# A change to a kernel

A Trainium2 kernel in Tile for eight cores. Each change is traced through the code before it is run; then its result is given, and at the end why.

## The inputs

From the reference program:

~~~python
D_MODEL = 1024
BATCH = 1
SEQ = 256
DEPTH = 2
HEAD_DIM = 64
RMS_EPS = 1e-6
ROPE_THETA = 10000.0
Q_BLOCK = 128
N_BRANCHES = 3
BRANCH_WIDTH = 512
SSM_WIDTH = BRANCH_WIDTH
SSM_GROUP = 16
SSM_GROUPS = SSM_WIDTH // SSM_GROUP
SSM_STATE = 64
DT_MIN = 0.001
DT_MAX = 0.1
NSA_HEADS = 8
NSA_KV_HEADS = 2
NSA_GROUP = NSA_HEADS // NSA_KV_HEADS
NSA_WIDTH = NSA_HEADS * HEAD_DIM
NSA_KV_COLS = 3 * 2 * NSA_KV_HEADS * HEAD_DIM
NSA_GATE_COLS = 3 * NSA_HEADS
CMP_LEN = 32
CMP_STRIDE = 16
CMP_HIDDEN = 128
SEL_LEN = 64
SEL_TOPK = 16
WINDOW = 512
FORCE_BONUS = 1e6
SB_HEADS = 8
SB_WIDTH = SB_HEADS * HEAD_DIM
D_FF = 2816
CONV_WIDTH = 3
IN_WIDTH = SSM_WIDTH + NSA_WIDTH + NSA_KV_COLS + NSA_GATE_COLS + 3 * SB_WIDTH + N_BRANCHES * D_MODEL
kernel_name = "hybrid_s5_nsa_stickbreak_gated_merge"
~~~

The reference program's inputs, by name, type and shape, before any split over the cores:

~~~text
x: bfloat16 [1, 256, 1024]
norm_mix: bfloat16 [2, 1024]
w_in: bfloat16 [2, 1024, 6424]
ssm_lam_re: bfloat16 [2, 32, 64]
ssm_lam_im: bfloat16 [2, 32, 64]
ssm_log_step: bfloat16 [2, 32]
ssm_b_re: bfloat16 [2, 32, 64, 16]
ssm_b_im: bfloat16 [2, 32, 64, 16]
ssm_c_re: bfloat16 [2, 32, 16, 64]
ssm_c_im: bfloat16 [2, 32, 16, 64]
ssm_d: bfloat16 [2, 32, 16]
ssm_w_glu: bfloat16 [2, 512, 512]
cmp_w1_k: bfloat16 [2, 32, 64, 128]
cmp_w2_k: bfloat16 [2, 128, 64]
cmp_pos_k: bfloat16 [2, 32, 64]
cmp_w1_v: bfloat16 [2, 32, 64, 128]
cmp_w2_v: bfloat16 [2, 128, 64]
cmp_pos_v: bfloat16 [2, 32, 64]
w_branch: bfloat16 [2, 3, 512, 1024]
w_out: bfloat16 [2, 1024, 1024]
norm_ffn: bfloat16 [2, 1024]
ffn_w_up: bfloat16 [2, 1024, 5632]
ffn_conv_w: bfloat16 [2, 3, 5632]
ffn_conv_b: bfloat16 [2, 5632]
ffn_w_down: bfloat16 [2, 2816, 1024]
norm_final: bfloat16 [1024]
~~~

## The kernel

This version passes the check below. Parts that the changes do not touch are left out, as marked.

~~~python
import math
import numpy as np
import concourse.bass as bass
from concourse import mybir
F32 = mybir.dt.float32
BF = mybir.dt.bfloat16
ALU = mybir.AluOpType
AF = mybir.ActivationFunctionType
AX = mybir.AxisListType
MESH = ("core_a", "core_b", "hbm")
GROUPS = [list(range(8))]
L = 2
NEG = -1e30
GC = 0.7978845608028654
KEEP = {"BX", "cy", "K", "cc", "ss", "us", "md"}
ALIAS = {"tc": "big"}
FPIECE = (128, 128, 96)
def input_shard_spec():
    return {
        "ssm_lam_re": (None, MESH, None),
        "ssm_lam_im": (None, MESH, None),
        "ssm_log_step": (None, MESH),
# ... lines 23 to 52 left out
    mult = np.concatenate([np.arange(9), 8 * np.arange(32)]).astype(np.float32)
    mult = np.broadcast_to(mult[None, :], (128, 41))
# ... lines 55 to 58 left out
def kernel(tc, ins, outs):
    nc = tc.nc
    out = outs[0]
    SP, ACT, DVE, POOL, PE = nc.sync, nc.scalar, nc.vector, nc.gpsimd, nc.tensor
# ... lines 63 to 70 left out
    ):
        def T(shape, dt, name):
            return sb.tile(shape, dt, name=name)
        def TL(shape, dt, name, l):
            if name in KEEP:
                return sb.tile(shape, dt, name=f"{name}_{l}")
            return sb.tile(shape, dt, tag=ALIAS.get(name, name), name=f"{name}_{l}")
        def PS(name, dt=F32):
            return psp.tile([128, 512 if dt == F32 else 1024], dt, tag="ps", name=name)
        def TMP(shape, dt, name):
            return tmp.tile(shape, dt, tag=name, name=name)
        def load(t, src, **kw):
            return SP.dma_start(out=t, in_=src, **kw)
        def aload(t, src, **kw):
            return ACT.dma_start(out=t, in_=src, **kw)
        def mm(o, lhsT, rhs, start, stop, **kw):
            PE.matmul(o, lhsT=lhsT, rhs=rhs, start=start, stop=stop, **kw)
        def warm(n, dep):
            p = PS("warm")
            for _ in range(n):
                PE.matmul(p[:, 0:256], lhsT=dep[:, 0:128], rhs=dep[:, 0:256], start=True, stop=True)
        def act(o, i, f, **kw):
            ACT.activation(o, i, f, **kw)
        def bc(ap, shape):
            return ap.to_broadcast(shape)
        e = {}
# ... lines 97 to 106 left out
        E = [e, e]
# ... lines 108 to 110 left out
        pid = SP.partition_id()
        kvh = pid // 4
# ... lines 113 to 116 left out
        dcol = T([64, 2], BF, "dcol")
        def load_c():
            for g in range(2):
                src = ins["ssm_log_step"].rearrange("l (h g) -> g (l h)", g=2)[g:g + 1, :]
                load(lst[64 * g:64 * g + 64, :], bc(src, [64, 4]), allow_slow_non_contiguous=True)
            load(lam[:, 0, :], ins["ssm_lam_re"].rearrange("l (h g) p -> (g p) (l h)", g=2), allow_slow_non_contiguous=True)
            load(lam[:, 1, :], ins["ssm_lam_im"].rearrange("l (h g) p -> (g p) (l h)", g=2), allow_slow_non_contiguous=True)
            for ri, nm in enumerate(("re", "im")):
                load(braw[:, ri], ins["ssm_b_" + nm].rearrange("l (h g) p j -> (g p) (l h) j", g=2))
            for ri, nm in enumerate(("re", "im")):
                for l in range(L):
                    src = ins["ssm_c_" + nm][l].rearrange("g i p -> (g i) p").unsqueeze(1)
                    load(craw[:, l, ri], bc(src, [64, 2, 64]))
            load(dcol[:], ins["ssm_d"].rearrange("l g i -> (g i) l"), allow_slow_non_contiguous=True)
        cst = T([128, c1np.shape[1]], BF, "cst")
        xs = e["xf"][:].rearrange("p a b -> p (a b)").bitcast(BF)[:, 0:2048].rearrange("p (t c) -> p t c", t=2)
        for t in range(2):
            aload(xs[:, t, :], ins["x"][0, t * 128:(t + 1) * 128, :])
        aload(cst[:], c1d[:, :])
        ident, swapm = cst[:, 0:128], cst[:, 128:256]
        maskS, maskZ, maskC = cst[:, 256:384], cst[:, 384:512], cst[:, 512:544]
        gmix0 = T([128, 8], BF, "gmix0")
        aload(gmix0[:], ins["norm_mix"][0].rearrange("(p k) -> p k", p=128))
        tab = T([128, c2np.shape[1]], F32, "tab")
        aload(tab[:], c2d[:, :])
        cosT, sinT = tab[:, 0:256], tab[:, 256:512]
        multT, validT = tab[:, 512:553], tab[:, 553:555]
        xo = T([128, 2, 128], BF, "xo")
        load(xo[:], ins["x"][0][:, bass.ds(pid * 128, 128)].rearrange("(t p) c -> p t c", p=128))
        W = [{}, {}]
        def after(tile_ap, gate):
            if gate is not None:
                POOL.tensor_copy(tile_ap, gate)
        def dup_in(l):
            for t in ("u", "q"):
                (POOL if l else DVE).tensor_copy(W[l][t][:, :, 64:128], W[l][t][:, :, 0:64])
        def load_in(l, gate=None):
            w = W[l]
            win = ins["w_in"][l].rearrange("(p k) c -> p k c", p=128)
            w["u"] = TL([128, 8, 128], BF, "wu", l)
            w["kv"] = TL([128, 8, 128], BF, "wkv", l)
            w["q"] = TL([128, 8, 128], BF, "wq", l)
            w["k12"] = TL([128, 8, 128], BF, "wk12", l)
            w["sb"] = TL([128, 8, 128], BF, "wsb", l)
            w["vg"] = TL([128, 8, 195], BF, "wvg", l)
            for t in ("u", "kv", "q", "k12", "sb"):
                after(w[t][0:1, 0, 0:128:64], None if gate is None else gate[0:1, 0:2])
            after(w["vg"][0:1, 0, 0:195:64], None if gate is None else gate[0:1, 0:4])
            def wload(dst, col):
                load(dst, win[:, :, bass.ds(col, dst.shape[2])])
            wload(w["u"][:, :, 0:64], pid * 64)
            for i in range(2):
                wload(w["kv"][:, :, 64 * i:64 * i + 64], kvh * 64 + 1024 + 128 * i)
            wload(w["q"][:, :, 0:64], pid * 64 + 512)
            if l == 0:
                dup_in(0)
                load_c()
            for i in range(2):
                wload(w["k12"][:, :, 64 * i:64 * i + 64], kvh * 64 + 1280 + 256 * i)
            for i in range(2):
                wload(w["sb"][:, :, 64 * i:64 * i + 64], pid * 64 + 1816 + 512 * i)
            for i in range(2):
                wload(w["vg"][:, :, 64 * i:64 * i + 64], kvh * 64 + 1408 + 256 * i)
            wload(w["vg"][:, :, 128:192], pid * 64 + 2840)
            load(w["vg"][:, :, 192:195], win[:, :, bass.ds(pid * 3 + 1792, 3)], allow_slow_non_contiguous=True)
        def load_cmp(l, gate=None):
            w = W[l]
            w["pos"] = TL([32, 128], BF, "pos", l)
            w["w1"] = TL([128, 32, 128], BF, "wcmp", l)
            w["w2"] = TL([128, 2, 64], BF, "w2c", l)
            after(w["w1"][:, 0, 0:1], None if gate is None else gate[:, 0:1])
            for i, nm in enumerate(("k", "v")):
                load(w["pos"][:, 64 * i:64 * i + 64], ins["cmp_pos_" + nm][l])
                load(w["w1"][64 * i:64 * i + 64], ins["cmp_w1_" + nm][l].rearrange("l d e -> d l e"))
                load(w["w2"][:, i, :], ins["cmp_w2_" + nm][l])
            w["glu"] = TL([128, 4, 64], BF, "glu", l)
            load(w["glu"][:], ins["ssm_w_glu"][l].rearrange("(p k) d -> p k d", p=128))
        def load_mg(l, gate=None):
            w = W[l]
            win = ins["w_in"][l].rearrange("(p k) c -> p k c", p=128)
            w["mg"] = TL([128, 8, 3, 128], BF, "wmg", l)
            after(w["mg"][0:1, 0, :, 0:1], gate)
            for i in range(3):
                load(w["mg"][:, :, i, :], win[:, :, bass.ds(pid * 128 + 3352 + 1024 * i, 128)])
        def load_mid(l, gate=None):
            w = W[l]
            w["br"] = TL([128, 3, 4, 128], BF, "wbr", l)
            after(w["br"][0:1, :, 0, 0:1], gate)
            load(w["br"][:], ins["w_branch"][l].rearrange("n (p k) d -> p n k d", p=128))
            w["out"] = TL([128, 8, 128], BF, "wout", l)
            load(w["out"][:], ins["w_out"][l].rearrange("(p k) d -> p k d", p=128))
        def load_up(l, gate=None):
            w = W[l]
            w["up"] = TL([128, 8, 2, 352], BF, "wup", l)
            after(w["up"][0:1, 0, :, 0:1], None if gate is None else gate[:, 0:2])
            w["crow"] = TL([4, 2, 352], BF, "crow", l)
            w["brow"] = TL([1, 2, 352], BF, "brow", l)
            for i in range(2):
                load(w["crow"][0:3, i, :], ins["ffn_conv_w"][l][:, bass.ds(pid * 352 + 2816 * i, 352)])
                load(w["crow"][3:4, i, :], ins["ffn_conv_b"][l:l + 1, bass.ds(pid * 352 + 2816 * i, 352)])
                load(w["brow"][0:1, i, :], ins["ffn_conv_b"][l:l + 1, bass.ds(pid * 352 + 2816 * i, 352)])
            wu = ins["ffn_w_up"][l].rearrange("(p k) c -> p k c", p=128)
            for i in range(2):
                load(w["up"][:, :, i, :], wu[:, :, bass.ds(pid * 352 + 2816 * i, 352)])
        def load_down(l, gate=None):
            w = W[l]
            w["down"] = TL([128, 3, 8, 128], BF, "wdn", l)
            after(w["down"][:, :, 0, 0:1], gate)
            wd = ins["ffn_w_down"][l].rearrange("(r x) d -> r x d", r=8)
            for j, n in enumerate(FPIECE):
                a = n // 8
                for r in range(8):
                    load(w["down"][a * r:a * r + a, j], wd[r, 128 * j:128 * j + n, :].rearrange("(a b) d -> a b d", b=8))
        load_in(0)
        load_cmp(0)
        load_mg(0)
        load_mid(0)
        load_up(0)
        gcol = T([128, 3], BF, "gcol")
        for l in range(L):
            load(gcol[:, l:l + 1], ins["norm_ffn"][l].rearrange("(p o) -> p o", o=1))
        load(gcol[:, 2:3], ins["norm_mix"][1, bass.ds(pid * 128, 128)].rearrange("(p o) -> p o", o=1))
        gc32 = T([128, 3, 2], F32, "gc32")
        gfin = T([128, 128], BF, "gfin")
        load(gfin[:], bc(ins["norm_final"].rearrange("(o c) -> o c", o=1), [128, 128]))
        onesF = T([128, 128], F32, "onesF")
        DVE.memset(onesF[:], 1.0)
        onesB = T([128, 256], BF, "onesB")
        DVE.memset(onesB[:], 1.0)
        nhalf = T([128, 2], F32, "nhalf")
        POOL.memset(nhalf[:], -0.5)
# ... lines 248 to 259 left out
            def reduce_turns(dst, src, shape, name):
                k = T(shape, F32, name)
                DVE.tensor_scalar(k[:], src, big, big, ALU.add, ALU.subtract)
                DVE.tensor_tensor(dst, src, k[:], ALU.subtract)
# ... lines 264 to 279 left out
        def ssm_mid(pre):
# ... lines 281 to 289 left out
            TT = DVE.tensor_tensor
# ... lines 291 to 314 left out
        def ssm_c():
            cts = []
            for l in range(L):
# ... lines 318 to 321 left out
                for ri, sgn in ((0, 1.0), (1, -1.0)):
                    for g in range(2):
                        P = slice(64 * g, 64 * g + 64)
# ... lines 325 to 328 left out
        def ssm_tables(l, pre, cts, beng, ceng, mgate=None, tgate=None, bgate=None, cgate=None):
# ... lines 330 to 351 left out
            for g in range(2):
                P = slice(64 * g, 64 * g + 64)
# ... lines 354 to 376 left out
            for g in range(2):
                P = slice(64 * g, 64 * g + 64)
# ... lines 379 to 403 left out
        def conv_tables(l):
            w = W[l]
            cp = PS(f"convp{l}", BF)
            wc = TL([128, 3, 2, 4], F32, f"wc", l)
            dg = TL([128, 2, 3, 3, 128], BF, f"dg", l)
            for j, n in enumerate(FPIECE):
                for i in range(2):
                    o = (j * 2 + i) * 4
                    PE.transpose(cp[0:n, o:o + 4], w["crow"][:, i, 128 * j:128 * j + n], ident[0:4, 0:4])
            flat = "p a b c -> p (a b c)"
            DVE.tensor_copy(wc[:, 0:2].rearrange(flat), cp[:, 0:16])
            DVE.tensor_copy(wc[0:96, 2:3].rearrange(flat), cp[0:96, 16:24])
            for j, n in enumerate(FPIECE):
                for i in range(2):
                    for k in range(3):
                        if k == 0 or j == 2:
                            act(dg[0:n, i, j, k, 0:n], ident[0:n, 0:n], AF.Copy, scale=wc[0:n, j, i, k:k + 1])
                        else:
                            DVE.tensor_scalar(dg[0:n, i, j, k, 0:n], ident[0:n, 0:n], wc[0:n, j, i, k:k + 1], None, ALU.mult)
            return dg
        def pos_bias(l):
            w = W[l]
            pp = PS(f"posp{l}", BF)
            pt = TL([128, 32], BF, f"post", l)
            PE.transpose(pp[:, 0:32], w["pos"][:], ident[0:32, 0:32])
            DVE.tensor_copy(pt[:], pp[:, 0:32])
            b = TL([128, 2], F32, f"posbias", l)
            for i in range(2):
                R = slice(64 * i, 64 * i + 64)
                pb = PS(f"posb{l}{i}")
                for m in range(32):
                    mm(pb[:, 0:1], w["w1"][R, m, :], pt[R, m:m + 1], m == 0, m == 31)
                DVE.tensor_copy(b[:, i:i + 1], pb[:, 0:1])
            return b
        def rstd_from(sscol, tag):
            ms = T([128, 2], F32, "ms" + tag)
            DVE.tensor_scalar(ms[:], sscol, 1.0 / 1024, 1e-6, ALU.mult, ALU.add)
            r = T([128, 2], F32, "rstd" + tag)
            POOL.tensor_tensor(r[:], ms[:], nhalf[:], ALU.pow)
            return r
        def rstd_bcast(r, tag):
            dg = TMP([128, 2, 128], F32, "rdiag")
            DVE.tensor_tensor(dg[:], bc(identF[:].unsqueeze(1), [128, 2, 128]), bc(r[:].unsqueeze(2), [128, 2, 128]), ALU.mult)
            p = PS("rbp" + tag)
            mm(p[:, 0:256], onesF[:], dg[:].rearrange("p a b -> p (a b)"), True, True)
            rb = TMP([128, 256], F32, "rb")
            act(rb[:], p[:, 0:256], AF.Copy)
            return rb
        def ss_from_rows(rows, tag):
            p = PS("ssc" + tag)
            for i in range(2):
                mm(p[:, i:i + 1], rows[:, 128 * i:128 * i + 128], onesF[0:8, 0:1], True, True)
            return p[:, 0:2]
        UB = [[T([128, 258], BF, f"ub{j}{i}") for i in range(2)] for j in range(3)]
        for row in UB:
            for ub in row:
                POOL.memset(ub[:, 0:2], 0.0)
# ... lines 461 to 464 left out
        xg = sb.tile([128, 8, 256], BF, tag="wdn", name="xg0")
        xgl = sb.tile([128, 8, 256], BF, tag="gy", name="xgl0")
# ... lines 467 to 475 left out
        junk = sb.tile([128, 1024], BF, tag="big", name="junk")
# ... lines 477 to 484 left out
        with tc.collective(replica_groups=GROUPS, shared_outs=shared, sems=24) as cc:
            sem_i = [0]
            def bcast(dst, src, pattern, **kw):
                s = cc.sems[sem_i[0]]
                sem_i[0] += 1
                inc = cc.remote_dma_broadcast_einops(dst, src, remote_sem=s, repeat=pattern, sizes=kw or None)
                cc.wait_inc(s, inc, acquire=[dst])
            PB = [None, None]
            xin = {"own": xown, "hi": xg, "lo": xgl}
            st = {}
            def layer(l):
                w, e = W[l], E[l]
                xown, xg, xgl = xin["own"], xin["hi"], xin["lo"]
                def proj(lhs, name, fine=False):
                    p = PS(name)
                    for k in range(8):
                        mm(p[:, 0:256], lhs(k), xg[:, k, :], k == 0, k == 7 and not fine)
                    for k in range(8 if fine else 0):
                        mm(p[:, 0:256], lhs(k), xgl[:, k, :], False, k == 7)
                    return p
                def wcol(n):
                    return lambda k: w[n][:, k, :]
                def values(t):
                    pv = PS(f"pv{l}{t}")
                    for k in range(8):
                        mm(pv[:, 0:195], xg[:, k, 128 * t:128 * t + 128], w["vg"][:, k, :], k == 0, k == 7)
                    return pv
                def raw_of(p, scale, n=128):
                    raw = TMP([128, 256], F32, "roperaw")
                    act(raw[0:n], p[0:n, 0:256], AF.Copy, scale=scale)
                    return raw
# ... lines 516 to 525 left out
                def split(x32, name):
                    hi = TL([128, 256], BF, name + "h", l)
                    lo = TL([128, 256], BF, name + "l", l)
                    ACT.copy(hi[:], x32[:])
                    DVE.tensor_tensor(lo[:], x32[:], hi[:], ALU.subtract)
                    return hi, lo
                flat3 = "p a b -> p (a b)"
                flat4 = "p a b c -> p (a b c)"
                def evac_u(pu):
                    u2 = TL([128, 256], BF, f"u2", l)
                    u2v = u2[:].rearrange("p (c t) -> p c t", t=8)
                    puv = pu[:, 0:256].rearrange("p (c t) -> p c t", t=8)
                    rbv = rb[:].rearrange("p (c t) -> p c t", t=8)
                    POOL.memset(u2v[64:128, :, 0:1], 0.0)
                    DVE.tensor_tensor(u2[0:64, :], pu[0:64, 0:256], rb[0:64, :], ALU.mult)
                    DVE.tensor_tensor(u2v[64:128, :, 1:8], puv[64:128, :, 0:7], rbv[64:128, :, 0:7], ALU.mult)
                    return u2v
                def v2(t):
                    return t[:].rearrange("p r h c -> p r (h c)")
                def chunk_states(s, u2v):
                    xst = PS(f"xst{l}")
                    for i in range(4):
                        ri, h = i // 2, i % 2
                        for m in range(4):
                            mm(xst[:, 32 * i:32 * i + 32], s["BX"][:, h, ri, m, :], u2v[:, :, 7 - 2 * m], m == 0, m == 3)
                    xv = xst[:, 0:128].rearrange("p (r f) -> p r f", r=2)
                    ga = TL([128, 2, 2, 32], F32, f"ga", l)
                    gb = TL([128, 2, 2, 32], F32, f"gb", l)
                    DVE.tensor_tensor(v2(ga), xv, v2(s["cc"]), ALU.mult)
                    for ri in range(2):
                        DVE.tensor_tensor(v2(gb)[:, ri], xv[:, 1 - ri], v2(s["ss"])[:, ri], ALU.mult)
                    DVE.tensor_tensor(v2(ga), v2(ga), v2(gb), ALU.add)
                    gs = TL([128, 2, 2, 32], F32, f"gs", l)
                    DVE.tensor_tensor_scan(gs[:].rearrange(flat4), s["md"][:].rearrange(flat4), ga[:].rearrange(flat4), 0.0, ALU.mult, ALU.add)
                    DVE.tensor_tensor(v2(ga), v2(gs), v2(s["cc"]), ALU.mult)
                    for ri in range(2):
                        DVE.tensor_tensor(v2(gb)[:, ri], v2(gs)[:, 1 - ri], v2(s["us"])[:, ri], ALU.mult)
                    H = TL([128, 2, 2, 32], BF, f"H", l)
                    DVE.tensor_tensor(v2(H), v2(ga), v2(gb), ALU.add)
                    return H
                def ssm_out(s, u2v, H):
                    py = PS(f"py{l}")
                    pyv = py[0:64, 0:256].rearrange("p (c t) -> p c t", t=8)
                    for m in range(4):
                        mm(pyv[:, :, 2 * m:8], s["K"][:, m, :], u2v[:, :, 0:8 - 2 * m], m == 0, False)
                    for t in range(8):
                        for i in range(4):
                            ri, h = i // 2, i % 2
                            mm(pyv[:, 1:32, t], s["CY"][:, ri, h, t + 1, :], H[:, ri, h, 0:31], False, t == 7 and i == 3)
                    yq = TL([64, 256], F32, f"yq", l)
                    act(yq[:], py[0:64, 0:256], AF.Square)
                    DVE.tensor_scalar(yq[:], yq[:], 0.044715, 1.0, ALU.mult, ALU.add)
                    DVE.tensor_tensor(yq[:], py[0:64, 0:256], yq[:], ALU.mult)
                    act(yq[:], yq[:], AF.Tanh, scale=GC)
                    y2 = TL([64, 256], BF, f"y2", l)
                    DVE.scalar_tensor_tensor(y2[:], yq[:], 1.0, py[0:64, 0:256], ALU.add, ALU.mult)
                    bcast(e["y"][:], y2[:], "R (a b) f -> S (R a) b f", b=4)
                    y4 = TL([64, 256], BF, f"y4", l)
                    act(y4[:], y2[:], AF.Copy, scale=0.25)
                    return y4
                def evac_values(pvs):
                    for t, pv in enumerate(pvs):
                        act(v12[:, t].rearrange(flat3), pv[:, 0:128], AF.Copy, scale=r[:, t:t + 1])
                        act(vsb[:, t], pv[:, 128:192], AF.Copy, scale=r[:, t:t + 1])
                        act(gt[:, t], pv[:, 192:195], AF.Tanh, scale=rh[:, t:t + 1])
                    DVE.tensor_scalar(gt[:], gt[:], 0.5, 0.5, ALU.mult, ALU.add)
                    for t in range(2):
                        DVE.tensor_scalar(gt[:, t, 0:1], gt[:, t, 0:1], validT[:, t:t + 1], None, ALU.mult)
                hx = TL([128, 2, 15], F32, f"hx", l)
                def hidden():
                    for i in range(2):
                        R = slice(64 * i, 64 * i + 64)
                        hp = PS(f"hp{l}{i}")
                        for m in range(32):
                            mm(hp[:, 0:15], w["w1"][R, m, :], kvs[R, m:m + 225:16], m == 0, m == 31)
                        DVE.tensor_scalar(hx[:, i], hp[:, 0:15], PB[l][:, i:i + 1], None, ALU.add)
                    hq = TL([128, 2, 15], F32, f"hq", l)
                    DVE.tensor_tensor(hq[:], hx[:], hx[:], ALU.mult)
                    DVE.tensor_scalar(hq[:], hq[:], 0.044715, 1.0, ALU.mult, ALU.add)
                    DVE.tensor_tensor(hq[:], hq[:], hx[:], ALU.mult)
                    act(hq[:], hq[:], AF.Tanh, scale=GC)
                    hg = TL([128, 2, 15], BF, f"hg", l)
                    DVE.scalar_tensor_tensor(hg[:], hq[:], 1.0, hx[:], ALU.add, ALU.mult)
                    return hg
                def blocks(hg):
                    kcp = PS(f"kcp{l}")
                    mm(kcp[0:64, 0:15], w["w2"][:, 0, :], hg[:, 0, :], True, True)
                    mm(kcp[0:15, 64:128], hg[:, 1, :], w["w2"][:, 1, :], True, True)
                    kc = TL([64, 16], BF, f"kc", l)
                    POOL.memset(kc[:, 15:16], 0.0)
                    act(kc[:, 0:15], kcp[0:64, 0:15], AF.Copy, scale=0.5)
                    vc = TL([15, 64], BF, f"vc", l)
                    act(vc[:], kcp[0:15, 64:128], AF.Copy, scale=0.5)
                    return kc, vc
                def scores(name, qh, ql_, kh, kl_, mask):
                    sp = PS(name)
                    for q_, k_, first in ((qh, kh, True), (ql_, kh, False), (qh, kl_, False)):
                        mm(sp[:, 0:128], q_[:, 0:128], k_[:, 0:128], first, False)
                    mm(sp[:, 0:128], ident, mask, False, True)
                    for q_, k_, first in ((qh, kh, True), (ql_, kh, False), (qh, kl_, False)):
                        mm(sp[:, 128:384], q_[:, 128:256], k_[:, 0:256], first, False)
                    mm(sp[:, 256:384], ident, mask, False, True)
                    return sp
                nm = TL([128, 2, 3], F32, f"nm", l)
# ... lines 630 to 635 left out
                TS = ((0, slice(0, 128)), (1, slice(128, 384)))
                def branch_scores(a):
                    R = slice(64 * a, 64 * a + 64)
                    sp = scores(f"s{a}{l}", qr[R], ql[R], kr[R], kl[R], maskS)
                    for t, sl in TS:
                        DVE.tensor_reduce(nm[:, t, a + 1:a + 2], sp[:, sl], AX.X, ALU.max, negate=True)
                        act(pr[a][:, sl], sp[:, sl], AF.Exp, bias=nm[:, t, a + 1:a + 2], accum_out=sm[:, t, a + 1:a + 2])
                def block_scores(kc):
                    scp = PS(f"sc{l}")
                    for t in range(2):
                        mm(scp[:, 16 * t:16 * t + 16], qr[0:64, 128 * t:128 * t + 128], kc[:], True, False)
                        mm(scp[:, 16 * t:16 * t + 16], ident, maskC[:, 16 * t:16 * t + 16], False, True)
                    DVE.tensor_reduce(nm[:, :, 0], scp[:, 0:32].rearrange("p (t n) -> p t n", t=2), AX.X, ALU.max, negate=True)
                    for t in range(2):
                        act(prc[:, t], scp[:, 16 * t:16 * t + 16], AF.Exp, bias=nm[:, t, 0:1], accum_out=sm[:, t, 0:1])
                rc = TL([128, 2, 3], F32, f"rc", l)
                def weigh():
                    DVE.reciprocal(rc[:, :, 1:3], sm[:, :, 1:3])
                    DVE.tensor_tensor(rc[:, :, 1:3], rc[:, :, 1:3], gt[:, :, 1:3], ALU.mult)
                    for a in range(2):
                        for t, sl in TS:
                            DVE.tensor_scalar(pr[a][:, sl], pr[a][:, sl], rc[:, t, a + 1:a + 2], None, ALU.mult)
                def weigh_c():
                    DVE.reciprocal(rc[:, :, 0:1], sm[:, :, 0:1])
                    DVE.tensor_tensor(rc[:, :, 0:1], rc[:, :, 0:1], gt[:, :, 0:1], ALU.mult)
                    for t in range(2):
                        DVE.tensor_scalar(prc[:, t], prc[:, t], rc[:, t, 0:1], None, ALU.mult)
                def attend_t():
                    pt = TL([128, 6, 128], BF, f"pt", l)
                    tp = PS(f"tp{l}", BF)
                    for a in range(2):
                        for j in range(3):
                            o = (3 * a + j) * 128
                            PE.transpose(tp[:, o:o + 128], pr[a][:, 128 * j:128 * j + 128], ident)
                    tpc = PS(f"tpc{l}", BF)
                    for t in range(2):
                        PE.transpose(tpc[0:16, 128 * t:128 * t + 128], prc[:, t], ident)
                    for a in range(2):
                        (DVE.tensor_copy if a else ACT.copy)(pt[:, 3 * a:3 * a + 3].rearrange(flat3), tp[:, 384 * a:384 * a + 384])
                    ptc = TL([16, 256], BF, f"ptc", l)
                    DVE.tensor_copy(ptc[:], tpc[0:16, 0:256])
                    st["pt"] = pt, ptc
                def attend_o(vc):
                    pt, ptc = st["pt"]
                    on = PS(f"on{l}")
                    lo_, hi_ = on[0:64, 0:128], on[0:64, 128:256]
                    mm(lo_, v12[:, 0, 0], pt[:, 0], True, False)
                    mm(lo_, v12[:, 0, 1], pt[:, 3], False, False)
                    mm(lo_, vc[:], ptc[0:15, 0:128], False, True)
                    mm(hi_, v12[:, 0, 0], pt[:, 1], True, False)
                    mm(hi_, v12[:, 1, 0], pt[:, 2], False, False)
                    mm(hi_, v12[:, 0, 1], pt[:, 4], False, False)
                    mm(hi_, v12[:, 1, 1], pt[:, 5], False, False)
                    mm(hi_, vc[:], ptc[0:15, 128:256], False, True)
                    ob = TL([64, 256], BF, f"ob", l)
                    ACT.copy(ob[:], on[0:64, 0:256])
                    bcast(e["o"][1][:], ob[:], "R (a b) f -> S (R a) b f", b=4)
                def stick():
                    zp = scores(f"zp{l}", qs[0:64], qsl[0:64], ks[:, 0], ks[:, 1], maskZ)
                    zt = TL([128, 384], F32, f"zt", l)
                    act(zt[:], zp[:, 0:384], AF.Tanh, scale=0.0625)
                    DVE.tensor_scalar(zt[:], zt[:], -0.5, 0.5, ALU.mult, ALU.add)
                    pc = TL([128, 386], F32, f"pc", l)
                    wz = TL([128, 384], BF, f"wz", l)
                    for o, po, n in ((0, 0, 128), (128, 129, 256)):
                        POOL.memset(pc[:, po + n:po + n + 1], 1.0)
                        DVE.tensor_tensor_scan(pc[:, po:po + n][:, ::-1], zt[:, o:o + n][:, ::-1], onesB[:, 0:n], 1.0, ALU.mult, ALU.mult)
                        DVE.tensor_tensor(wz[:, o:o + n], pc[:, po + 1:po + n + 1], pc[:, po:po + n], ALU.subtract)
                    return wz
                def stick_t(wz):
                    tz = PS(f"tz{l}", BF)
                    for j in range(3):
                        PE.transpose(tz[:, 128 * j:128 * j + 128], wz[:, 128 * j:128 * j + 128], ident)
                    wt = TL([128, 3, 128], BF, f"wt", l)
                    ACT.copy(wt[:].rearrange(flat3), tz[:, 0:384])
                    return wt
                def stick_o(wt):
                    os_ = PS(f"os{l}")
                    mm(os_[0:64, 0:128], vsb[:, 0], wt[:, 0], True, True)
                    mm(os_[0:64, 128:256], vsb[:, 0], wt[:, 1], True, False)
                    mm(os_[0:64, 128:256], vsb[:, 1], wt[:, 2], False, True)
                    osb = TL([64, 256], BF, f"osb", l)
                    ACT.copy(osb[:], os_[0:64, 0:256])
                    bcast(e["o"][2][:], osb[:], "R (a b) f -> S (R a) b f", b=4)
                def glu(y4):
                    pg = PS(f"pg{l}")
                    for k in range(4):
                        mm(pg[0:64, 0:256], w["glu"][:, k, :], e["y"][:, k, :], k == 0, k == 3)
                    tg = TL([64, 256], BF, f"tg", l)
                    act(tg[:], pg[0:64, 0:256], AF.Tanh, scale=0.25)
                    oy = TL([64, 256], BF, f"oy", l)
                    DVE.scalar_tensor_tensor(oy[:], tg[:], 1.0, y4[:], ALU.add, ALU.mult)
                    bcast(e["o"][0][:], oy[:], "R (a b) f -> S (R a) b f", b=4)
                mgate = TL([128, 3, 256], BF, f"mgate", l)
                def merge_gate(n):
                    pm = proj(lambda k: w["mg"][:, k, n, :], f"pm{l}{n}")
                    mraw = TMP([128, 256], F32, "xgo")
                    DVE.tensor_tensor(mraw[:], pm[:, 0:256], rb[:], ALU.mult)
                    act(mgate[:, n], mraw[:], AF.Tanh, scale=0.5)
                def qk_split(nm_, raw, name):
                    return split(rope(raw, name, None), nm_)
                def sb_split(psb):
                    s32 = TMP([128, 256], F32, "ropem1")
                    DVE.tensor_tensor(s32[:], psb[:, 0:256], rb[:], ALU.mult)
                    hi, lo = split(s32, "qs")
                    ks = TL([64, 2, 256], BF, f"ks", l)
                    ACT.copy(ks[:, 0], hi[64:128, :])
                    POOL.tensor_copy(ks[:, 1], lo[64:128, :])
                    return hi, lo, ks
                cosr = TL([128, 256], F32, f"cosr", l)
                sinr = TL([128, 256], F32, f"sinr", l)
                rh = TL([128, 2], F32, f"rh", l)
                kvs = TL([128, 256], BF, f"kvs", l)
                def tables():
                    DVE.tensor_scalar(rh[:], r[:], 0.5, None, ALU.mult)
                    DVE.tensor_tensor(cosr[:], cosT, rb[:], ALU.mult)
                    DVE.tensor_tensor(sinr[:], sinT, rb[:], ALU.mult)
                def v_of(pkv):
                    DVE.tensor_tensor(kvs[64:128, :], pkv[64:128, 0:256], rb[64:128, :], ALU.mult)
                if l == 0:
                    r = rstd_from(ss0[:], "m0")
                    pkv = proj(wcol("kv"), "pkv0")
                    pu = proj(wcol("u"), "pu0")
                    rawc = raw_of(pkv, 1.0, 64)
# ... lines 760 to 765 left out
                    rawq = raw_of(pq, 0.125)
                    act(prime[:, 0:1], rawq[:, 0:1], AF.Tanh)
                    v_of(pkv)
                    rope(rawc, "kc0", kvs, 64)
                    pk = proj(wcol("k12"), "pk0", True)
                    rawk = raw_of(pk, 1.0)
                    qr, ql = qk_split("qr", rawq, "q0")
                    psb = proj(wcol("sb"), "psb0", True)
                    fin[0]()
                    kr, kl = qk_split("kr", rawk, "k0")
                    qs, qsl, ks = sb_split(psb)
                    pvs = [values(0), values(1)]
                    H = chunk_states(s, u2v)
                    branch_scores(0)
                    evac_values(pvs)
                    wz = stick()
                    fin[1]()
                    y4 = ssm_out(s, u2v, H)
                    PB[0] = pos_bias(0)
                    hg = hidden()
                    branch_scores(1)
                    st["cts"] = cts, y4[0:1, 0:1]
                    wt = stick_t(wz)
                    kc, vc = blocks(hg)
                    stick_o(wt)
                    block_scores(kc)
                    weigh()
                    merge_gate(2)
                    weigh_c()
                    glu(y4)
                    attend_t()
                    merge_gate(0)
                    attend_o(vc)
                    DVE.tensor_copy(gc32[:, :, 0], gcol[:])
                    DVE.tensor_scalar(gc32[:, :, 1], gcol[:], 0.5, None, ALU.mult)
                    merge_gate(1)
                    order = (2, 0, 1)
                else:
                    s = st["s1"]
                    pu = proj(wcol("u"), "pu1")
                    r = rstd_from(ss_from_rows(e["s2"], "m1"), "m1")
                    pkv = proj(wcol("kv"), "pkv1")
                    rawc = raw_of(pkv, 1.0, 64)
                    pvs = [values(0)]
                    rb = rstd_bcast(r, "m1")
                    pq = proj(wcol("q"), "pq1", True)
                    g1 = TMP([128, 4], BF, "gate1")
                    POOL.tensor_copy(g1[:], xgl[:, 0, 0:4])
                    load_cmp(1, g1)
                    load_mg(1, g1[0:1, 0:3])
                    load_mid(1, g1[0:1, 0:3])
                    u2v = evac_u(pu)
                    H = chunk_states(s, u2v)
                    tables()
                    rawq = raw_of(pq, 0.125)
                    pk = proj(wcol("k12"), "pk1", True)
                    v_of(pkv)
                    rope(rawc, "kc1", kvs, 64)
                    qr, ql = qk_split("qr", rawq, "q1")
                    rawk = raw_of(pk, 1.0)
                    y4 = ssm_out(s, u2v, H)
                    kr, kl = qk_split("kr", rawk, "k1")
                    psb = proj(wcol("sb"), "psb1", True)
                    branch_scores(0)
                    qs, qsl, ks = sb_split(psb)
                    load_up(1, y4[0:1, 0:2])
                    PB[1] = pos_bias(1)
                    hg = hidden()
                    wz = stick()
                    pvs.append(values(1))
                    evac_values(pvs)
                    branch_scores(1)
                    kc, vc = blocks(hg)
                    block_scores(kc)
                    weigh()
                    merge_gate(2)
                    wt = stick_t(wz)
                    stick_o(wt)
                    weigh_c()
                    glu(y4)
                    attend_t()
                    merge_gate(0)
                    attend_o(vc)
                    merge_gate(1)
                    order = (2, 0, 1)
                gy = TL([128, 3, 256], F32, f"gy", l)
                mb = TL([128, 256], BF, f"mb", l)
                for idx, n in enumerate(order):
                    pb = PS(f"pb{l}{n}")
                    for k in range(4):
                        mm(pb[:, 0:256], w["br"][:, n, k, :], e["o"][n][:, k, :], k == 0, k == 3)
                    DVE.scalar_tensor_tensor(gy[:, n], mgate[:, n], 1.0, pb[:, 0:256], ALU.add, ALU.mult)
                    if idx == 1:
                        DVE.tensor_tensor(gy[:, order[0]], gy[:, order[0]], gy[:, n], ALU.add)
                DVE.tensor_tensor(mb[:], gy[:, order[0]], gy[:, order[2]], ALU.add)
                bcast(e["m"][:], mb[:], "R (a b) f -> S (R a) b f", b=8)
                if l == 0:
                    load_down(0)
                dg = conv_tables(l)
                warm(11, mb)
                po = PS(f"po{l}")
                for k in range(8):
                    mm(po[:, 0:256], w["out"][:, k, :], e["m"][:, k, :], k == 0, k == 7)
                def send_x(psrc, xold, xnew, gi, dst, sdst, tag, ldst=None):
                    g32 = gc32[:, gi]
                    xgo = TMP([128, 256], F32, "xgo")
                    DVE.tensor_scalar(xgo[:], xold[:], g32[:, 0:1], None, ALU.mult)
                    xb = TMP([128, 256], BF, "xb")
                    DVE.scalar_tensor_tensor(xb[:], psrc, g32[:, 1:2], xgo[:], ALU.mult, ALU.add)
                    bcast(dst[:], xb[:], "R (a b) f -> S (R a) b f", b=8)
                    DVE.scalar_tensor_tensor(xnew[:], psrc, 0.5, xold[:], ALU.mult, ALU.add)
                    sq = TMP([128, 256], BF, "sq")
                    act(sq[:], xnew[:], AF.Square)
                    sp = PS("ssp" + tag)
                    mm(sp[0:1, 0:256], onesB[:, 0:1], sq[:], True, True)
                    sr = TMP([128, 256], F32, "ropem2")[0:1]
                    ACT.copy(sr[:], sp[0:1, 0:256])
                    bcast(sdst[:], sr[:], "R p f -> S (R p) f")
                    if ldst is not None:
                        xl = TMP([128, 256], BF, "xl")
                        DVE.scalar_tensor_tensor(xl[:], xnew[:], g32[:, 0:1], xb[:], ALU.mult, ALU.subtract)
                        bcast(ldst[:], xl[:], "R (a b) f -> S (R a) b f", b=8)
                    return xb
                x1 = TL([128, 256], F32, f"x1", l)
                xb1 = send_x(po[:, 0:256], xown, x1, l, e["x1"], e["s1"], f"f{l}")
                warm(7, xb1)
                def pup(j, i):
                    n = FPIECE[j]
                    pu_ = PS(f"pup{l}{j}{i}")
                    for k in range(8):
                        mm(pu_[0:n, 0:256], w["up"][:, k, i, 128 * j:128 * j + n], e["x1"][:, k, :], k == 0, k == 7)
                    return pu_
                ubd = {}
                def evac_up(j, i, pu_):
                    n = FPIECE[j]
                    DVE.tensor_tensor(UB[j][i][0:n, 2:258], pu_[0:n, 0:256], rb2[0:n, :], ALU.mult)
                def conv(j, i):
                    n = FPIECE[j]
                    cp = PS(f"cv{l}{j}{i}")
                    mm(cp[0:n, 0:256], w["brow"][0:1, i, 128 * j:128 * j + n], onesB[0:1, :], True, False)
                    for k in range(3):
                        mm(cp[0:n, 0:256], dg[0:n, i, j, k, 0:n], UB[j][i][0:n, k:k + 256], False, k == 2)
                    return cp
                ABs = []
                def glu_ffn(j, c0, c1):
                    n = FPIECE[j]
                    th = TMP([128, 256], BF, "th")
                    act(th[0:n], c0[0:n, 0:256], AF.Tanh, scale=0.5)
                    sg = TMP([128, 256], BF, "sg")
                    DVE.scalar_tensor_tensor(sg[0:n], th[0:n], 1.0, c0[0:n, 0:256], ALU.add, ALU.mult)
                    ab = TL([128, 256], BF, f"ab{j}", l)
                    DVE.tensor_tensor(ab[0:n], sg[0:n], c1[0:n, 0:256], ALU.mult)
                    bcast(e["a"][j][:], ab[0:n], "R (a b) f -> S (R a) b f", b=8)
                    ABs.append(ab)
                if l == 0:
                    g1 = TMP([128, 4], BF, "gate1")
                    POOL.tensor_copy(g1[:], e["x1"][:, 0, 0:4])
                    load_in(1, g1)
                else:
                    load_down(1, e["x1"][:, 0, 0:3])
                p00 = pup(0, 0)
                r2 = rstd_from(ss_from_rows(e["s1"], f"f{l}"), f"f{l}")
                if l == 0:
                    zg = TMP([128, 1], F32, "zg")
                    POOL.tensor_copy(zg[:], xb1[:, 0:1])
                    st["zg"] = zg
                    st["s1"], st["fin1"] = ssm_tables(1, pre, st["cts"][0], DVE, POOL, st["cts"][1], mb[0:1, 0:4], st["zg"][:], None)
                p01 = pup(0, 1)
                rb2 = rstd_bcast(r2, f"f{l}")
                p10 = pup(1, 0)
                evac_up(0, 0, p00)
                p11 = pup(1, 1)
                evac_up(0, 1, p01)
                c00 = conv(0, 0)
                evac_up(1, 0, p10)
                c01 = conv(0, 1)
                evac_up(1, 1, p11)
                p20 = pup(2, 0)
                glu_ffn(0, c00, c01)
                c10 = conv(1, 0)
                evac_up(2, 0, p20)
                p21 = pup(2, 1)
                c11 = conv(1, 1)
                evac_up(2, 1, p21)
# ... lines 950 to 953 left out
                if l == 0:
                    pd = PS(f"pd{l}")
                    for j, n in enumerate(FPIECE):
                        if j == 2:
                            warm(6, ABs[2][0:96])
                        for k in range(8):
                            mm(pd[:, 0:256], w["down"][0:n, j, k, :], e["a"][j][:, k, :], j == 0 and k == 0, j == 2 and k == 7)
                    x2 = TL([128, 256], F32, f"x2", l)
                    dup_in(1)
# ... lines 963 to 1001 left out
~~~

## The check

Each version is built for the chip and then run in the instruction-level simulator with its race detector on. The run must end, and the outputs must be finite and agree with the reference within bounds. A version can fail by a data race, a semaphore race, a deadlock, NaN or inf, wrong values, a read of memory that it has not written, or a refusal by the build. The simulator fills memory that was never written with NaN and refuses most reads of bytes that still belong to an earlier tile. Tile gives a tile its slot at its first write; tiles of one tag take their slots in the order in which the code first writes them, while other ready work may be reordered; a deadlock over slots is found when the kernel is built.

## Change 1, to the kernel above

~~~diff
--- before.py
+++ after.py
@@ -150,35 +150,37 @@
         def dup_in(l):
             for t in ("u", "q"):
                 (POOL if l else DVE).tensor_copy(W[l][t][:, :, 64:128], W[l][t][:, :, 0:64])
-        def load_in(l, gate=None):
+        def load_in(l, part=None, gate=None):
             w = W[l]
             win = ins["w_in"][l].rearrange("(p k) c -> p k c", p=128)
-            w["u"] = TL([128, 8, 128], BF, "wu", l)
-            w["kv"] = TL([128, 8, 128], BF, "wkv", l)
-            w["q"] = TL([128, 8, 128], BF, "wq", l)
-            w["k12"] = TL([128, 8, 128], BF, "wk12", l)
-            w["sb"] = TL([128, 8, 128], BF, "wsb", l)
-            w["vg"] = TL([128, 8, 195], BF, "wvg", l)
-            for t in ("u", "kv", "q", "k12", "sb"):
-                after(w[t][0:1, 0, 0:128:64], None if gate is None else gate[0:1, 0:2])
-            after(w["vg"][0:1, 0, 0:195:64], None if gate is None else gate[0:1, 0:4])
             def wload(dst, col):
                 load(dst, win[:, :, bass.ds(col, dst.shape[2])])
-            wload(w["u"][:, :, 0:64], pid * 64)
-            for i in range(2):
-                wload(w["kv"][:, :, 64 * i:64 * i + 64], kvh * 64 + 1024 + 128 * i)
-            wload(w["q"][:, :, 0:64], pid * 64 + 512)
-            if l == 0:
-                dup_in(0)
-                load_c()
-            for i in range(2):
-                wload(w["k12"][:, :, 64 * i:64 * i + 64], kvh * 64 + 1280 + 256 * i)
-            for i in range(2):
-                wload(w["sb"][:, :, 64 * i:64 * i + 64], pid * 64 + 1816 + 512 * i)
-            for i in range(2):
-                wload(w["vg"][:, :, 64 * i:64 * i + 64], kvh * 64 + 1408 + 256 * i)
-            wload(w["vg"][:, :, 128:192], pid * 64 + 2840)
-            load(w["vg"][:, :, 192:195], win[:, :, bass.ds(pid * 3 + 1792, 3)], allow_slow_non_contiguous=True)
+            def wtile(key, n):
+                w[key] = TL([128, 8, n], BF, "w" + key, l)
+                after(w[key][0:1, 0, 0:n:64], None if gate is None else gate[:, 0:(n + 63) // 64])
+            if part in (None, 0):
+                for key in ("u", "kv", "q"):
+                    wtile(key, 128)
+                wload(w["u"][:, :, 0:64], pid * 64)
+                for i in range(2):
+                    wload(w["kv"][:, :, 64 * i:64 * i + 64], kvh * 64 + 1024 + 128 * i)
+                wload(w["q"][:, :, 0:64], pid * 64 + 512)
+                if l == 0:
+                    dup_in(0)
+                    load_c()
+            if part in (None, 1):
+                for key in ("k12", "sb"):
+                    wtile(key, 128)
+                for i in range(2):
+                    wload(w["k12"][:, :, 64 * i:64 * i + 64], kvh * 64 + 1280 + 256 * i)
+                for i in range(2):
+                    wload(w["sb"][:, :, 64 * i:64 * i + 64], pid * 64 + 1816 + 512 * i)
+            if part in (None, 2):
+                wtile("vg", 195)
+                for i in range(2):
+                    wload(w["vg"][:, :, 64 * i:64 * i + 64], kvh * 64 + 1408 + 256 * i)
+                wload(w["vg"][:, :, 128:192], pid * 64 + 2840)
+                load(w["vg"][:, :, 192:195], win[:, :, bass.ds(pid * 3 + 1792, 3)], allow_slow_non_contiguous=True)
         def load_cmp(l, gate=None):
             w = W[l]
             w["pos"] = TL([32, 128], BF, "pos", l)
@@ -210,11 +212,9 @@
             w["up"] = TL([128, 8, 2, 352], BF, "wup", l)
             after(w["up"][0:1, 0, :, 0:1], None if gate is None else gate[:, 0:2])
             w["crow"] = TL([4, 2, 352], BF, "crow", l)
-            w["brow"] = TL([1, 2, 352], BF, "brow", l)
             for i in range(2):
                 load(w["crow"][0:3, i, :], ins["ffn_conv_w"][l][:, bass.ds(pid * 352 + 2816 * i, 352)])
                 load(w["crow"][3:4, i, :], ins["ffn_conv_b"][l:l + 1, bass.ds(pid * 352 + 2816 * i, 352)])
-                load(w["brow"][0:1, i, :], ins["ffn_conv_b"][l:l + 1, bass.ds(pid * 352 + 2816 * i, 352)])
             wu = ins["ffn_w_up"][l].rearrange("(p k) c -> p k c", p=128)
             for i in range(2):
                 load(w["up"][:, :, i, :], wu[:, :, bass.ds(pid * 352 + 2816 * i, 352)])
@@ -420,7 +420,7 @@
                             act(dg[0:n, i, j, k, 0:n], ident[0:n, 0:n], AF.Copy, scale=wc[0:n, j, i, k:k + 1])
                         else:
                             DVE.tensor_scalar(dg[0:n, i, j, k, 0:n], ident[0:n, 0:n], wc[0:n, j, i, k:k + 1], None, ALU.mult)
-            return dg
+            return dg, wc
         def pos_bias(l):
             w = W[l]
             pp = PS(f"posp{l}", BF)
@@ -428,12 +428,12 @@
             PE.transpose(pp[:, 0:32], w["pos"][:], ident[0:32, 0:32])
             DVE.tensor_copy(pt[:], pp[:, 0:32])
             b = TL([128, 2], F32, f"posbias", l)
+            pb = PS(f"posb{l}")
             for i in range(2):
                 R = slice(64 * i, 64 * i + 64)
-                pb = PS(f"posb{l}{i}")
                 for m in range(32):
-                    mm(pb[:, 0:1], w["w1"][R, m, :], pt[R, m:m + 1], m == 0, m == 31)
-                DVE.tensor_copy(b[:, i:i + 1], pb[:, 0:1])
+                    mm(pb[:, i:i + 1], w["w1"][R, m, :], pt[R, m:m + 1], m == 0, m == 31)
+            DVE.tensor_copy(b[:], pb[:, 0:2])
             return b
         def rstd_from(sscol, tag):
             ms = T([128, 2], F32, "ms" + tag)
@@ -593,12 +593,13 @@
                         DVE.tensor_scalar(gt[:, t, 0:1], gt[:, t, 0:1], validT[:, t:t + 1], None, ALU.mult)
                 hx = TL([128, 2, 15], F32, f"hx", l)
                 def hidden():
+                    hp = PS(f"hp{l}")
                     for i in range(2):
                         R = slice(64 * i, 64 * i + 64)
-                        hp = PS(f"hp{l}{i}")
                         for m in range(32):
-                            mm(hp[:, 0:15], w["w1"][R, m, :], kvs[R, m:m + 225:16], m == 0, m == 31)
-                        DVE.tensor_scalar(hx[:, i], hp[:, 0:15], PB[l][:, i:i + 1], None, ALU.add)
+                            mm(hp[:, 16 * i:16 * i + 15], w["w1"][R, m, :], kvs[R, m:m + 225:16], m == 0, m == 31)
+                    hp2 = hp[:, 0:32].rearrange("p (i n) -> p i n", i=2)[:, :, 0:15]
+                    DVE.tensor_tensor(hx[:], hp2, bc(PB[l][:].unsqueeze(2), [128, 2, 15]), ALU.add)
                     hq = TL([128, 2, 15], F32, f"hq", l)
                     DVE.tensor_tensor(hq[:], hx[:], hx[:], ALU.mult)
                     DVE.tensor_scalar(hq[:], hq[:], 0.044715, 1.0, ALU.mult, ALU.add)
@@ -772,28 +773,30 @@
                     qr, ql = qk_split("qr", rawq, "q0")
                     psb = proj(wcol("sb"), "psb0", True)
                     fin[0]()
+                    PB[0] = pos_bias(0)
                     kr, kl = qk_split("kr", rawk, "k0")
                     qs, qsl, ks = sb_split(psb)
                     pvs = [values(0), values(1)]
                     H = chunk_states(s, u2v)
                     branch_scores(0)
                     evac_values(pvs)
+                    branch_scores(1)
+                    hg = hidden()
                     wz = stick()
+                    kc, vc = blocks(hg)
                     fin[1]()
+                    block_scores(kc)
                     y4 = ssm_out(s, u2v, H)
-                    PB[0] = pos_bias(0)
-                    hg = hidden()
-                    branch_scores(1)
+                    load_in(1, 0, y4[0:1, 0:4])
                     st["cts"] = cts, y4[0:1, 0:1]
                     wt = stick_t(wz)
-                    kc, vc = blocks(hg)
                     stick_o(wt)
-                    block_scores(kc)
+                    load_in(1, 1, wt[0:1, 0, 0:4])
                     weigh()
+                    weigh_c()
                     merge_gate(2)
-                    weigh_c()
+                    attend_t()
                     glu(y4)
-                    attend_t()
                     merge_gate(0)
                     attend_o(vc)
                     DVE.tensor_copy(gc32[:, :, 0], gcol[:])
@@ -811,7 +814,6 @@
                     pq = proj(wcol("q"), "pq1", True)
                     g1 = TMP([128, 4], BF, "gate1")
                     POOL.tensor_copy(g1[:], xgl[:, 0, 0:4])
-                    load_cmp(1, g1)
                     load_mg(1, g1[0:1, 0:3])
                     load_mid(1, g1[0:1, 0:3])
                     u2v = evac_u(pu)
@@ -860,8 +862,9 @@
                 DVE.tensor_tensor(mb[:], gy[:, order[0]], gy[:, order[2]], ALU.add)
                 bcast(e["m"][:], mb[:], "R (a b) f -> S (R a) b f", b=8)
                 if l == 0:
+                    load_in(1, 2, mb[0:1, 0:4])
                     load_down(0)
-                dg = conv_tables(l)
+                dg, wcv = conv_tables(l)
                 warm(11, mb)
                 po = PS(f"po{l}")
                 for k in range(8):
@@ -888,11 +891,13 @@
                     return xb
                 x1 = TL([128, 256], F32, f"x1", l)
                 xb1 = send_x(po[:, 0:256], xown, x1, l, e["x1"], e["s1"], f"f{l}")
-                warm(7, xb1)
-                def pup(j, i):
+                warm(5, xb1)
+                def pup(j, i, mid=None):
                     n = FPIECE[j]
                     pu_ = PS(f"pup{l}{j}{i}")
                     for k in range(8):
+                        if mid is not None and k == 5:
+                            mid()
                         mm(pu_[0:n, 0:256], w["up"][:, k, i, 128 * j:128 * j + n], e["x1"][:, k, :], k == 0, k == 7)
                     return pu_
                 ubd = {}
@@ -902,29 +907,31 @@
                 def conv(j, i):
                     n = FPIECE[j]
                     cp = PS(f"cv{l}{j}{i}")
-                    mm(cp[0:n, 0:256], w["brow"][0:1, i, 128 * j:128 * j + n], onesB[0:1, :], True, False)
                     for k in range(3):
-                        mm(cp[0:n, 0:256], dg[0:n, i, j, k, 0:n], UB[j][i][0:n, k:k + 256], False, k == 2)
+                        mm(cp[0:n, 0:256], dg[0:n, i, j, k, 0:n], UB[j][i][0:n, k:k + 256], k == 0, k == 2)
                     return cp
                 ABs = []
                 def glu_ffn(j, c0, c1):
                     n = FPIECE[j]
                     th = TMP([128, 256], BF, "th")
-                    act(th[0:n], c0[0:n, 0:256], AF.Tanh, scale=0.5)
+                    cb = TMP([128, 256], F32, "xgo")
+                    act(cb[0:n], c0[0:n, 0:256], AF.Identity, bias=wcv[0:n, j, 0, 3:4])
+                    act(th[0:n], cb[0:n], AF.Tanh, scale=0.5)
                     sg = TMP([128, 256], BF, "sg")
-                    DVE.scalar_tensor_tensor(sg[0:n], th[0:n], 1.0, c0[0:n, 0:256], ALU.add, ALU.mult)
+                    DVE.scalar_tensor_tensor(sg[0:n], th[0:n], 1.0, cb[0:n], ALU.add, ALU.mult)
                     ab = TL([128, 256], BF, f"ab{j}", l)
-                    DVE.tensor_tensor(ab[0:n], sg[0:n], c1[0:n, 0:256], ALU.mult)
+                    DVE.scalar_tensor_tensor(ab[0:n], c1[0:n, 0:256], wcv[0:n, j, 1, 3:4], sg[0:n], ALU.add, ALU.mult)
                     bcast(e["a"][j][:], ab[0:n], "R (a b) f -> S (R a) b f", b=8)
                     ABs.append(ab)
                 if l == 0:
                     g1 = TMP([128, 4], BF, "gate1")
                     POOL.tensor_copy(g1[:], e["x1"][:, 0, 0:4])
-                    load_in(1, g1)
+                    load_cmp(1, g1)
                 else:
                     load_down(1, e["x1"][:, 0, 0:3])
-                p00 = pup(0, 0)
-                r2 = rstd_from(ss_from_rows(e["s1"], f"f{l}"), f"f{l}")
+                sc2 = []
+                p00 = pup(0, 0, lambda: sc2.append(ss_from_rows(e["s1"], f"f{l}")))
+                r2 = rstd_from(sc2[0], f"f{l}")
                 if l == 0:
                     zg = TMP([128, 1], F32, "zg")
                     POOL.tensor_copy(zg[:], xb1[:, 0:1])
~~~

### Trace

1. The hunks in order.
 - `load_in` is split in three parts, with signature `(l, part=None, gate=None)`; tiles wu, wkv, wq, wk12, wsb, wvg keep their tags, and the gate slice becomes `gate[:, 0:(n + 63) // 64]`.
 - `brow` and its loads go.
 - `conv_tables` also returns `wc`.
 - `pos_bias` and `hidden` each use one PSUM tile for two column groups.
 - In layer 0, `pos_bias`, `hidden`, `blocks`, `block_scores` and `branch_scores(1)` move up, and `load_in(1, 0..2)` moves from after the x1 exchange to three earlier places.
 - `load_cmp(1)` moves from layer 1 into layer 0's FFN.
 - `warm(7)` becomes `warm(5)`, and `pup` gains `mid`.
 - `conv` drops its bias matmul; `glu_ffn` adds the bias through `wcv` and a TMP tile of tag `xgo`.

2. Do the split tiles keep their shapes and gates? `"w" + key` gives wu, wkv, wq, wk12, wsb, wvg. With n=128, `0:128:64` names 2 elements and (128+63)//64 = 2. With n=195, `0:195:64` names 0, 64, 128, 192, which is 4, and 258//64 = 4. The gates `y4[0:1, 0:4]`, `wt[0:1, 0, 0:4]` and `mb[0:1, 0:4]` are one partition by at least 4, so each shape matches. All are SBUF tiles, legal for POOL.

3. Is each old slot free of later readers at the new place? The tag is shared by the layer 0 and layer 1 tiles; the pool's bufs are in left-out lines, so a single slot is assumed. Part 0 replaces wu, wkv and wq. Their last layer-0 readers are `pu`, `pkv` and `pq`, all issued before `y4` in the text, so the release precedes the gate. Part 1 replaces wk12 and wsb, read by `pk` and `psb`, again earlier. Part 2 replaces wvg, read in `values(0)` and `values(1)`, also earlier. No reader of the layer 0 tiles follows in the text.

4. Does `W[l]` confuse the layers? `w = W[l]` with l=1 is a separate dict. `dup_in(1)` still follows all parts, at the end of layer 0, and writes columns 64:128 of u and q from 0:64. The gate `after` wrote columns 0 and 64 of partition 0; column 0 is overwritten by `wload`, and column 64 by `dup_in`. Writers are complete for u, q, kv, k12 and sb (two halves each) and vg (0:64, 64:128, 128:192, 192:195).

5. Do the new SP waits form a cycle? SP is in order, and `load_in(1, 0)` waits for the POOL copy on `y4`. What follows on SP is part 1, part 2, `load_down(0)`, then `load_cmp(1)`, gated on x1. Part 2 waits on `mb`, which needs glu, attention and merge. Those need `w["glu"]`, `w["mg"]` and `w["br"]` of layer 0, all loaded before. `load_down(0)` was already after `mb` and its tile shares tag wdn with `xg0`, whose last layer-0 reader is the final `merge_gate(1)`, before `mb`. The broadcasts' issuing queue is not printed, but no load waits on something later than its own text position. POOL copies also stand behind text-earlier work: `after` on wt waits for `stick_t`, and the following POOL memset of `kc` is now text-earlier. No cycle appears.

6. Does `load_cmp(1, g1)` replace live tiles? Tags: pos, wcmp, w2c, glu. Layer-0 readers: `pos_bias(0)` (pos, w1), `hidden` (w1), `blocks` (w2) and `glu(y4)`, all before the FFN. g1 is `TMP([128, 4])`, and `gate[:, 0:1]` is [128,1] against `w["w1"][:, 0, 0:1]`, [128,1]. This is a POOL copy, then DMA overwrites all of w1. Layer 1 reads them in `pos_bias(1)`, `hidden`, `blocks` and `glu(y4)`, later. Layer 0's `load_in(1, g1)` under the new signature would have passed g1 as `part`; that call is gone, and the first call `load_in(0)` gives None. Layer 1 makes its own `g1` for `load_mg` and `load_mid`.

7. PSUM groups in `pos_bias`. One bank, columns 0 and 1. Group i=0 runs m=0..31 with start at m=0, closing at m=31; then i=1 starts. The PSUM page of the Trainium skill states that `first_mm` clears bits over the bank, not data. Group 0 is finished, so column 0 keeps its sum; column 1 overwrites. i=0 uses lhsT rows 0:64 and i=1 rows 64:128, which are different row tiles with K=64.

8. Does that create a collision between row tiles? The PSUM page warns that two TensorE writes from different row tiles of one tiling mode into one bank and quadrant raise the collision error at four or more columns, and give silently wrong sums at one or two, and the Tile page says queue order alone does not separate row tiles: each needs its own PSUM tile. Here the matmuls of i=0, m=31 (row group 0:64, out `pb[:, 0:1]`) and i=1, m=0 (rows 64:128, out `pb[:, 1:2]`) are adjacent on PE, with no wait between them. The earlier code gave each i its own `pb` tile. `hidden` does likewise with `hp[:, 0:15]` and `hp[:, 16:31]`, 15 fp32 columns each.

9. Does the printed code already put different row tiles in one bank? `chunk_states` uses full 128 rows. `scores` mixes `qr[R]` with R of 64 rows and `ident` of 128 rows: for a=1 rows 64:128, then full rows. `block_scores` does the same with `qr[0:64]`, then `ident`. Those tiles overlap in rows, so the array cannot run them concurrently in separate rows. `attend_o` mixes K=128 with K=15, both starting at row 0, again overlapping. `conv` formerly mixed K=1 and K=128, overlapping. So disjoint row groups in one bank occur only in the two new places.

10. Does anything else separate the pair? At the boundary, i=1's weights `w["w1"][64:128, 0, :]` load into a different row group, and the TensorE page says such loads overlap in-flight matmuls and the tiles run concurrently. PE has no instruction between them in `pos_bias` or `hidden`. Nothing requires other PE work between them. This is a pair of accesses to one bank that only queue order relates.

11. `hidden`'s new operands: `hp2` is PSUM [128,2,15] from a 32-column view, and columns 15 and 31 are excluded, so no unwritten read. The bias is SBUF, broadcast with step 0: one PSUM input, legal. `PB[0]` is set by `pos_bias(0)` before `hidden`. `kvs` is written by `rope` and `v_of`, earlier.

12. Moved layer-0 consumers: `branch_scores(1)` needs qr and kr, present. `block_scores(kc)` needs qr and kc. `blocks` precedes it. `weigh_c` needs gt, from `evac_values`, earlier. `attend_t` needs `weigh` and `weigh_c`, both earlier. `st["cts"]` still precedes its use.

13. `wcv`: columns k=3 hold the bias, since `crow` row 3 is `ffn_conv_b` and the transposes give 4 columns per (j, i). Rows of j=2 are written for 0:96 and read with n=96. The first copy spans all 128 rows of 16 columns, all written by n=128 pieces. `act(... Identity, bias=...)` and the scalar operand are fp32 [n,1]. Values: th = tanh(0.5(c0+b)), sg=(th+1)(c0+b), ab=(c1+b1)·sg. Same result. `cb` under tag xgo shares shape and dtype with `xgo`, whose reader ends in `send_x`.

14. `pup` with `mid`: at k=5 `ss_from_rows` allocates another PSUM tile while pup's group is open; separate banks, so bits do not mix. `sc2[0]` is filled before use. Dropping `brow` leaves no printed reader. `xgo` bufs and the closing lines 950–953 are left out.

15. Weighing: gates, tags, new operands and the bias rewrite close. The fault found is two disjoint row tiles writing one bank back to back in `pos_bias`, and again in `hidden`. It is met first in `pos_bias(0)`. Whether the race detector models row-tile concurrency is the open point; if it treats PE queue order as enough, the version passes. The forecast is a PSUM bank conflict, with a pass as the real alternative.

Verdict before the run: it fails with a data race (chance of passing: 42 in 100).

### Result

The version failed with a data race.

~~~text
concourse.bass_interp.WorkerRaceCondition: Worker process crashed during simulation: 1 (exit code 1), 2 (exit code 1), 3 (exit code 1), 4 (exit code 1), 5 (exit code 1), 6 (exit code 1), 7 (exit code 1), 8 (exit code 1)
Worker 1 raised bass_rust.PsumBankConflict: PSUM bank conflict (core 0): PE WRITE(posb0_548) and the earlier PE WRITE(posb0_548) both use PSUM bank 2, partitions 0-31, and nothing orders them: the earlier instruction is PE instruction #273 and engine PE is only synchronized with PE instructions through #209. PSUM collision: two Tensor Engine matmuls from different row tiles (stationary operands at SBUF partitions 0 and 64, tiling mode 64x128) write the same PSUM bank quadrant (partitions 0-127 and 0-127) without ordering. The PE array runs different row tiles of one tiling mode concurrently; o [cut]
Prior Instruction I-580 :  PE Matmult out=[dt.float32@posb0_548_set:[[512, 128], [1, 1]]] in=[dt.bfloat16@post_0_544_set+31:[[32, 64], [1, 1]], dt.bfloat16@wcmp_0_166_set+3968:[[4096, 64], [1, 128]]] start_tensor_calc=False stop_tensor_calc=True tile_size=(64, 128) tile_position=(0, 0) ldweights=False  layer=timed_kernel
Current Instruction I-581 :  PE Matmult out=[dt.float32@posb0_548_set+1:[[512, 128], [1, 1]]] in=[dt.bfloat16@post_0_544_set+2048:[[32, 64], [1, 1]], dt.bfloat16@wcmp_0_166_set+262144:[[4096, 64], [1, 128]]] start_tensor_calc=True stop_tensor_calc=False tile_size=(64, 128) tile_position=(64, 0) ldweights=False  layer=timed_kernel
Prior Instruction Traceback:
File "kernel.py", line 1007, in kernel
layer(l)
File "kernel.py", line 776, in layer
PB[0] = pos_bias(0)
File "kernel.py", line 435, in pos_bias
mm(pb[:, i:i + 1], w["w1"][R, m, :], pt[R, m:m + 1], m == 0, m == 31)
~~~

## Trying a fix

Step 8 found it: I-580 (rows 0:64, column 0) and I-581 (rows 64:128, column 1) both write `posb0_548`, bank 2. `hidden` repeats the slip in `hp`, for both layers. Each `i` needs its own PSUM tile. The message is cut after "concurrently; o".

~~~diff
--- before.py
+++ after.py
@@ -429,10 +429,10 @@
             DVE.tensor_copy(pt[:], pp[:, 0:32])
             b = TL([128, 2], F32, f"posbias", l)
-            pb = PS(f"posb{l}")
             for i in range(2):
                 R = slice(64 * i, 64 * i + 64)
+                pb = PS(f"posb{l}{i}")
                 for m in range(32):
-                    mm(pb[:, i:i + 1], w["w1"][R, m, :], pt[R, m:m + 1], m == 0, m == 31)
-            DVE.tensor_copy(b[:], pb[:, 0:2])
+                    mm(pb[:, 0:1], w["w1"][R, m, :], pt[R, m:m + 1], m == 0, m == 31)
+                DVE.tensor_copy(b[:, i:i + 1], pb[:, 0:1])
             return b
         def rstd_from(sscol, tag):
@@ -594,11 +594,10 @@
                 hx = TL([128, 2, 15], F32, f"hx", l)
                 def hidden():
-                    hp = PS(f"hp{l}")
                     for i in range(2):
                         R = slice(64 * i, 64 * i + 64)
+                        hp = PS(f"hp{l}{i}")
                         for m in range(32):
-                            mm(hp[:, 16 * i:16 * i + 15], w["w1"][R, m, :], kvs[R, m:m + 225:16], m == 0, m == 31)
-                    hp2 = hp[:, 0:32].rearrange("p (i n) -> p i n", i=2)[:, :, 0:15]
-                    DVE.tensor_tensor(hx[:], hp2, bc(PB[l][:].unsqueeze(2), [128, 2, 15]), ALU.add)
+                            mm(hp[:, 0:15], w["w1"][R, m, :], kvs[R, m:m + 225:16], m == 0, m == 31)
+                        DVE.tensor_scalar(hx[:, i], hp[:, 0:15], PB[l][:, i:i + 1], None, ALU.add)
                     hq = TL([128, 2, 15], F32, f"hq", l)
                     DVE.tensor_tensor(hq[:], hx[:], hx[:], ALU.mult)
~~~

Two live PSUM tiles never share a bank, so the two row tiles of each function write different banks, and a reused bank waits for its DVE reader. The patch restores the slot demand of these two functions, but at the new earlier places, where the left-out bank count matters. The early weight loads, `mid` inside `pup` and the bias through `xgo` have not yet run to the end. None shows a fault in the printed lines, so a pass is likely. Chance of passing: 84 in 100.

The patched version passed the check.

The run confirms that with `PS(f"posb{l}{i}")` and `PS(f"hp{l}{i}")` the kernel passes; the patched version was not run on a chip. The patch cures the fault. It gives up one part of the change: the single copy in `pos_bias` and the single bias add in `hidden` are again two each. The `hp` hunks were not tested alone, so the run does not prove that they were needed.

## Why change 1 failed

The rule that decides the case is in the PSUM page of the Trainium skill and in the message: different row tiles of one tiling mode may run concurrently, so they may not write one bank quadrant unordered, and queue order is not enough. Before the change each `i` had its own PSUM tile. Two live tiles never share a bank, and a slot passes on only after its DVE reader.

On hardware the results would be at risk too: the page reports silently wrong sums at 1 to 2 columns per matmul, as in `pos_bias`, and error 1004 at 4 or more, as `hidden`'s 15 columns would be.

The trace in hindsight. Step 8 decided it, by naming the two adjacent matmuls and their row groups. Step 9 supported it by finding that the printed row tiles sharing a bank elsewhere overlap in rows. Both hold.

The result settles step 15's open doubt: the detector does model row-tile concurrency and does not accept PE queue order. `hidden` was step 8's second site; the patched version gives it separate tiles too, and no run shows its failure. Step 3's single slot per tag is an assumption on left-out lines. The patched version keeps the moved loads, the reordered layer 0, `mid` and the bias rewrite, so those closings hold in the simulator.

To carry over. When a change merges PSUM tiles of loops whose matmuls take operands from different partition ranges, check whether matmuls of disjoint row tiles of one tiling mode, with only queue order between them, now write one bank quadrant; separate columns and PE queue order do not protect them.
